# A change to a kernel

A Trainium2 kernel in Tile. Each change is traced through the code before it is run; then its result is given, and at the end why.

## The inputs

From the reference program:

~~~python
D_MODEL = 1024
BATCH = 1
SEQ = 1024
DEPTH = 1
HG_EXPAND = 128
HG_HEADS = D_MODEL // HG_EXPAND
HG_DK = HG_EXPAND
HG_DV = D_MODEL // HG_HEADS
HG_QK = HG_HEADS * HG_DK
HG_WIDTH = HG_HEADS * HG_DV
HG_CHUNK = 64
RET_HEADS = D_MODEL // 256
RET_DK = D_MODEL // RET_HEADS
RET_DV = 2 * RET_DK
RET_QK = RET_HEADS * RET_DK
RET_WIDTH = RET_HEADS * RET_DV
RET_CHUNK = 128
ROPE_BASE = 10000.0
D_FF = 4 * D_MODEL
DEEPNORM_ALPHA = (2 * DEPTH) ** 0.25
DEEPNORM_BETA = (8 * DEPTH) ** -0.25
LN_EPS = 1e-5
HEAD_NORM_EPS = 1e-6
ADA_SCALE = 0.1
IN_SIZES = (HG_QK, HG_QK, HG_WIDTH, HG_WIDTH,
            RET_QK, RET_QK, RET_WIDTH, RET_WIDTH,
            D_MODEL, D_MODEL)
IN_WIDTH = sum(IN_SIZES)
kernel_name = "hgrn2_retention_gated_hybrid_deepnorm_adaln"
_drawn_inputs = setup_inputs
def setup_inputs(seed: int = 0) -> dict:
    key = jax.random.key(seed)
    ks = jax.random.split(key, 20)
    f32 = jnp.float32
    def nrm(k, shape, scale):
        return jax.random.normal(k, shape, f32) * scale
    x = nrm(ks[0], (BATCH, SEQ, D_MODEL), 1.0)
    c = nrm(ks[1], (BATCH, D_MODEL), 1.0)
    positions = jnp.broadcast_to(jnp.arange(SEQ, dtype=jnp.int32), (BATCH, SEQ))
    lb_logits = nrm(ks[2], (DEPTH, HG_QK), 0.5)
    w_ada = nrm(ks[3], (DEPTH, D_MODEL, 6 * D_MODEL), ADA_SCALE * D_MODEL ** -0.5)
    b_ada = nrm(ks[4], (DEPTH, 6 * D_MODEL), 0.01)
    w_in = nrm(ks[5], (DEPTH, D_MODEL, IN_WIDTH), D_MODEL ** -0.5)
    w_pa = nrm(ks[6], (DEPTH, HG_WIDTH, D_MODEL), HG_WIDTH ** -0.5)
    w_pb = nrm(ks[7], (DEPTH, RET_WIDTH, D_MODEL), RET_WIDTH ** -0.5)
    w_o = nrm(ks[8], (DEPTH, D_MODEL, D_MODEL), DEEPNORM_BETA * D_MODEL ** -0.5)
    ln1_g = 1.0 + nrm(ks[9], (DEPTH, D_MODEL), 0.02)
    ln1_b = nrm(ks[10], (DEPTH, D_MODEL), 0.02)
    w_up = nrm(ks[11], (DEPTH, D_MODEL, D_FF), D_MODEL ** -0.5)
    b_up = nrm(ks[12], (DEPTH, D_FF), 0.02)
    w_down = nrm(ks[13], (DEPTH, D_FF, D_MODEL), DEEPNORM_BETA * D_FF ** -0.5)
    b_down = nrm(ks[14], (DEPTH, D_MODEL), 0.02)
    ln2_g = 1.0 + nrm(ks[15], (DEPTH, D_MODEL), 0.02)
    ln2_b = nrm(ks[16], (DEPTH, D_MODEL), 0.02)
    return {"x": x, "c": c, "positions": positions, "lb_logits": lb_logits,
            "w_ada": w_ada, "b_ada": b_ada, "w_in": w_in, "w_pa": w_pa, "w_pb": w_pb,
            "w_o": w_o, "ln1_g": ln1_g, "ln1_b": ln1_b, "w_up": w_up, "b_up": b_up,
            "w_down": w_down, "b_down": b_down, "ln2_g": ln2_g, "ln2_b": ln2_b}
def setup_inputs(seed=0):
    import zlib
    import numpy as np
    out = dict(_drawn_inputs(seed))
    spreads = {}
    factors = {'b_ada': 4.632,
     'ln1_g': 2.721,
     'ln1_b': 2.771,
     'b_up': 4.681,
     'b_down': 18.06,
     'ln2_g': 8.215,
     'ln2_b': 8.181}
    for name, (base, spread) in spreads.items():
        noise = np.random.default_rng([zlib.crc32(name.encode()), seed]).standard_normal(out[name].shape)
        drawn = base * np.exp(spread * noise) if base else spread * noise
        out[name] = __import__('jax').numpy.asarray(drawn.astype(out[name].dtype))
    for name, factor in factors.items():
        out[name] = (out[name] * factor).astype(out[name].dtype)
    return out
~~~

## The kernel

This version passes the check below. Parts that the changes do not touch are left out, as marked.

~~~python
import math
from contextlib import ExitStack
from itertools import chain, islice
import numpy as np
import concourse.bass as bass
import concourse.tile as tile
from concourse import mybir
F32 = mybir.dt.float32
F32R = mybir.dt.float32r
I32 = mybir.dt.int32
U8 = mybir.dt.uint8
AF = mybir.ActivationFunctionType
# ... lines 13 to 15 left out
P = 128
# ... lines 17 to 19 left out
HH = 8
RH = 4
# ... lines 22 to 26 left out
C_HQ, C_HF, C_HI, C_HG = 0, 1024, 2048, 3072
# ... lines 28 to 30 left out
N_ROWS = 112
S_SHIFT1, S_SCALE1, S_GATE1, S_SHIFT2, S_SCALE2, S_GATE2 = range(6)
K_ID, K_CAUSAL, K_THETA, K_VSC, K_OSC = 0, 128, 256, 257, 289
N_CONST = 321
DOWN_TAIL = 8
# ... lines 36 to 46 stand in the diff
    c = np.zeros((P, N_CONST), np.float32)
    c[:, K_ID:K_ID + P] = np.eye(P, dtype=np.float32)
    j = np.arange(P)[:, None]
    i = np.arange(P)[None, :]
    c[:, K_CAUSAL:K_CAUSAL + P] = (i >= j).astype(np.float32)
# ... lines 52 to 54 left out
    lg = np.log1p(-np.exp2(np.float32(-5.0) - np.arange(RH, dtype=np.float32))).astype(np.float32)
    for h in range(RH):
# ... lines 57 to 64 left out
    for n, s in enumerate(H_SIZES):
        half, quad = j // s % 4, j // (4 * s) == r // (2 * s)
        for i, f in enumerate((r // s % 2 * 2, 1, 0)):
            o = P + 64 + 384 * n + 128 * i
            m[:, o:o + 64] = m[:, o + 64:o + 128] = (half == f) & quad
    return c, m
def weave(a, b, na, nb):
    da = db = False
    ia = ib = 0
    while not (da and db):
        if not da and (db or ia * nb <= ib * na):
            ia += 1
            da = next(a, a) is a
        elif not db:
            ib += 1
            db = next(b, b) is b
def mix(*parts):
    order = sorted((a + (b - a) * (i + 0.5) / n, j) for j, (g, n, a, b) in enumerate(parts) for i in range(n))
    for _, j in order:
        next(parts[j][0], None)
def drain(g):
    for _ in g:
        pass
LINE = 256
class Pool:
    def __init__(self, pool):
        self.pool = pool
    def tile(self, shape, dtype=F32, **kw):
        n, size = math.prod(shape[1:]), 1 if dtype == U8 else 4
        full = -(-n * size // LINE) * LINE // size
        if full == n:
            return self.pool.tile(list(shape), dtype, **kw)
        t = self.pool.tile([shape[0], full], dtype, **kw)[:, :n]
        return t if len(shape) == 2 else t.rearrange("p (a b) -> p a b", a=shape[1])
class Trunk:
# ... lines 100 to 115 stand in the diff
    def pool(self, name, side=None, stack=None, **kw):
        p = (stack or self.ctx).enter_context(self.tc.tile_pool(name=name, bufs=1, side=side, **kw))
        return p if kw else Pool(p)
    def ps(self, tag, shape=(P, 512)):
        bufs = {"d": 3, "a": 2, "b": 1, "c": 2}[tag]
        t = self.psum.tile([P, 512], F32, tag="ps_" + tag, bufs=bufs, name=self.uid("ps" + tag))
        return t[:shape[0], :shape[1]]
    def e2(self, dt=F32):
        return self.xp.tile([P, 512], dt, tag="e", bufs=N_SMALL, name=self.uid("e"))
    def e4(self, dt=F32):
        return self.xp.tile([P, T], dt, tag="fk", bufs=4, name=self.uid("fk"))
    def ut(self, dt=F32R, k=4):
        t = self.up.tile([P, 2048], dt, tag="U", bufs=N_LARGE, name=self.uid("U"))
        return t.rearrange("p (k t) -> p k t", k=k)
    def ublk(self, k, half):
        hi, lo = self.cb[("B11", "B12", "B21", "B22")[2 * (k // 4) + half]]
        return hi[:, k % 4], lo[:, k % 4]
    def split(self, hi, lo, src):
        self.nc.scalar.activation(hi, src, AF.Copy)
        self.nc.vector.tensor_tensor(lo, src, hi.bitcast(F32), op=ALU.subtract)
# ... lines 136 to 142 left out
    def spec_T(self, w, r0, c0, key, place=("w", "w")):
        tiles = []
        for t in (0, 1):
            ops = []
            for i in (0, 1):
                src = (lambda a, t=t: a[:, :, t * P:(t + 1) * P])
                ops.append(((lambda d, i=i: d.rearrange("p (k c) -> p k c", k=8)[:, 4 * i:4 * i + 4, :]), i, src))
# ... lines 150 to 153 left out
    def in_turn(self, a, b):
        (pa, ta), (pb, tb) = a, b
        tb = [(key, place, [(d, i + len(pa), s) for d, i, s in ops]) for key, place, ops in tb]
        return pa + pb, [ta[0], tb[0], ta[1], tb[1]]
    def specs_S(self, groups):
        V = self.nc.vector
# ... lines 160 to 188 left out
        V = self.nc.vector
# ... lines 190 to 303 left out
    def dense_T(self, wh, wl, half, rhs=None, tag="d"):
        rhs = rhs or self.ublk
        pd = self.ps(tag)
# ... lines 307 to 317 left out
        V = self.nc.vector
# ... lines 319 to 340 left out
    def et(self):
        return self.ev.tile([P, 512], F32, tag="e", bufs=self.e_bufs, name=self.uid("e"))
# ... lines 343 to 346 left out
    def seven(self, groups):
        V = self.nc.vector
        Z = self.ps("c")
        self.product(Z, groups[0][0], "A12", "B21", True)
        for g, (key, use) in enumerate(groups):
# ... lines 352 to 355 left out
            X = self.ps("d")
# ... lines 357 to 359 left out
            Y = self.ps("a")
# ... lines 361 to 376 left out
    def seven_rows(self, groups):
        V = self.nc.vector
# ... lines 379 to 394 left out
        for g, (key, use) in enumerate(groups):
            x1 = [self.keep(b) for b in Z]
            X = four("dddb")
# ... lines 398 to 400 left out
            Y = Z
# ... lines 402 to 421 left out
    def use_rows(self, dst, silu):
        def use(m, half, tt, src, bank):
            n = 4 * half + tt
            t = src
            if silu:
                t = self.et()
                self.nc.scalar.activation(t, src, AF.Sigmoid)
                self.nc.vector.tensor_tensor(t, t, src, op=ALU.mult)
            elif bank:
                t = self.keep(src)
            self.nc.gpsimd.dma_start(dst[m][n * P:n * P + P, :], t)
        return use
    def consts(self):
# ... lines 435 to 456 left out
        sg = self.small[:, 24:32]
        nc.scalar.activation(sg, c, AF.Sigmoid)
        self.cond = self.small[:, 32:40]
        nc.vector.tensor_tensor(self.cond, c, sg, op=ALU.mult)
# ... lines 461 to 480 left out
        self.lb = self.small[:, 56:64]
        nc.vector.tensor_tensor(self.lb, e, e, op=ALU.subtract)
        self.omlb = self.small[:, 64:72]
# ... lines 484 to 496 left out
    def start(self):
# ... lines 498 to 539 left out
        def turn(k, hf):
# ... lines 541 to 546 left out
            nc.scalar.activation(u, pt, AF.Identity,
                                 scale=self.mod[:, S_SCALE1 * 8 + k:S_SCALE1 * 8 + k + 1],
                                 bias=self.mod[:, S_SHIFT1 * 8 + k:S_SHIFT1 * 8 + k + 1])
# ... lines 550 to 556 left out
        banks = [[self.ps("d"), self.ps("d")], [self.ps("d"), self.ps("a")], [self.ps("a"), self.ps("b")]]
        ada(1)
        done = 1
        for k in range(KT):
# ... lines 561 to 563 left out
            for hf in (0, 1):
# ... lines 565 to 568 left out
                for (wh, wl), bk in zip(wt, banks):
                    self.mm3(bk[hf], wh[:, k], wl[:, k], *self.ublk(k, hf), k == 0, False)
            if k >= 4 and k < 7:
                next(combos)
        for j, ((wh, wl), bk) in enumerate(zip(wt, banks)):
# ... lines 574 to 579 left out
        return banks, combos
    def start_end(self, banks, combos):
        nc = self.nc
        nc.gpsimd.dma_start(self.mask8, self.i["k_mask"])
        for m in range(4):
            if m == 3:
                wh, wl = self.W(("gb", 1, 1))
                banks.append([])
            for hf in (0, 1):
                if m == 3:
                    banks[3].append(self.dense_T(wh, wl, hf))
                sg = self.wp.tile([P, 512], F32, tag="gate", bufs=2, name=self.uid("gate"))
                nc.scalar.activation(sg, banks[m][hf], AF.Sigmoid)
                nc.gpsimd.dma_start(self.gb_d[m][:, hf * 512:hf * 512 + 512], sg)
        drain(combos)
    def use_gate(self, dst, silu):
        def use(m, half, src, bank):
            nc = self.nc
            t = self.et()
            nc.scalar.activation(t, src, AF.Sigmoid)
            if silu:
# ... lines 601 to 606 stand in the diff
            if m == 0:
                kept[half] = src
                return
            V = self.nc.vector
            sl = slice(half * 512, half * 512 + 512)
            pe, po = kept[half], src
            cos, sin = self.cos[:, sl], self.sin[:, sl]
            t = [self.et() for _ in range(3)]
            V.tensor_tensor(t[0], pe, cos, op=ALU.mult)
            V.tensor_tensor(t[1], pe, sin, op=ALU.mult)
            V.tensor_tensor(t[2], po, sin, op=ALU.mult)
            V.tensor_tensor(t[0], t[0], t[2], op=ALU.subtract)
            V.tensor_tensor(pe, po, cos, op=ALU.mult)
            V.tensor_tensor(t[1], t[1], pe, op=ALU.add)
            for e in (0, 1):
                self.nc.gpsimd.dma_start(dst[e * P:(e + 1) * P, sl], t[e])
        return use
    def reload(self):
        t = self.ut(F32)
        self.nc.sync.dma_start(t.rearrange("p k t -> p (k t)"), self.b12_d)
        yield from self.combine("B12", t)
    def h_dense(self, p):
        self.hst[p] = [dict(), dict()]
        self.h_values(p)
        for hd in (0, 1):
            for what in ("hq", "hf"):
# ... lines 633 to 640 stand in the diff
        s = self.hst[p][hd]
        wh, wl = self.W((what, p, hd))
        if what == "hq":
            s["q"] = self.hq[hd]
        elif what == "hf":
            s["f"], s["k"] = self.e4(), self.e4()
        for hf in (0, 1):
            sl = slice(hf * 512, hf * 512 + 512)
            pd = self.dense_T(wh, wl, hf)
            if what == "hf":
                nc.scalar.activation(s["f"][:, sl], pd, AF.Sigmoid)
                nc.scalar.activation(s["k"][:, sl], pd, AF.Sigmoid, scale=-1.0)
                nc.scalar.activation(s["f"][:, sl], s["f"][:, sl], AF.Identity,
                                     scale=self.omlb[:, h:h + 1], bias=self.lb[:, h:h + 1])
            else:
                sg = self.e2()
                nc.scalar.activation(sg, pd, AF.Sigmoid)
                pr, sr = (a.rearrange("p (b two) -> p two b", two=2) for a in (pd, sg))
                nc.vector.scalar_tensor_tensor(s["q"][:, 0:2, hf * 256:hf * 256 + 256], pr, self.omlb[:, h:h + 1], sr,
                                               op0=ALU.mult, op1=ALU.mult)
            yield
    def h_values(self, p):
        v = self.hv[p % 2]
        self.hst[p][0]["v"] = self.hst[p][1]["v"] = v
        c0 = p % 2 * 256
        self.nc.sync.dma_start(v, self.hi_d[p // 2][:, c0:c0 + 256].rearrange("(t p) c -> p t c", p=P))
    def h_rec(self, p, hd):
        nc = self.nc
        h = 2 * p + hd
        s = self.hst[p][hd]
        q, f, k, v = s["q"], s["f"], s["k"], s["v"]
        S = [self.hS[(2 * h + hf) % len(self.hS)] for hf in (0, 1)]
        V = nc.vector
        fv = f.rearrange("p (b two) -> p two b", two=2)
# ... lines 675 to 687 left out
        X = self.hX
# ... lines 689 to 695 left out
        for ln, sz in enumerate(H_SIZES):
            B = T // (4 * sz)
# ... lines 698 to 709 left out
            for bk in range(4):
# ... lines 711 to 726 left out
                for j, (dst, src) in enumerate(((Sv[:, :, 1::2], pv[:, :, 0, 0::2]), (Sv[:, :, 2:4], pv[:, :, :, 1]),
                                                (Sv[:, :, 2:4], pv[:, :, 1, 0::2]))):
                    o = P + 64 + 384 * ln + 128 * j
                    V.copy_predicated(dst, self.mask8[:, o:o + 128].rearrange("p (b two s) -> p b two s", two=2, s=sz), src)
# ... lines 731 to 739 left out
        for hf in (0, 1):
            g = self.e2()
            nc.sync.dma_start(g, self.hg_d[h][:, hf * 512:hf * 512 + 512])
            pb = self.ps("b")
            for c in range(4):
                cs = slice(hf * 512 + c * P, hf * 512 + c * P + P)
                nc.tensor.transpose(pb[:, c * P:(c + 1) * P], k[:, cs], self.ident)
            kt = self.e2()
            nc.scalar.activation(kt, pb, AF.Copy)
            ob, sq = (self.e2().rearrange("p (c e) -> p c e", c=4) for _ in (0, 1))
            ms = self.xp.tile([P, 4], F32, tag="ms", bufs=2, name=self.uid("ms"))
            for c in range(4):
                n = 4 * hf + c
                cs = slice(n * P, n * P + P)
                vn = v[:, n, hd * P:(hd + 1) * P]
# ... lines 755 to 758 left out
                nc.scalar.activation(ob[:, c, :], po, AF.Copy)
                nc.scalar.activation(sq[:, c, :], ob[:, c, :], AF.Square, accum_out=ms[:, c:c + 1])
                if n < 7:
# ... lines 762 to 765 left out
                        nc.vector.tensor_copy(ns, pu)
                    else:
                        nc.vector.scalar_tensor_tensor(ns, state, Dt[:, n:n + 1], pu, op0=ALU.mult, op1=ALU.add)
                    state = ns
                yield
# ... lines 771 to 784 stand in the diff
        for c in range(4):
            r = nc.tensor.transpose(pb[:, c * P:(c + 1) * P], ob[:, c, :], self.ident)
            if c == 0:
                self.tc.keep_in_program_order(r)
# ... lines 789 to 801 stand in the diff
        for m in ms:
            wh, wl = self.W((what, m // 2, m % 2))
            for hf in (0, 1):
                pd = self.dense_T(wh, wl, hf)
                sg = self.e2()
                nc.scalar.activation(sg, pd, AF.Sigmoid)
                nc.gpsimd.dma_start(dst[m][:, hf * 512:hf * 512 + 512], sg)
                yield
    def h_merge(self):
        nc = self.nc
        o = []
        for e in range(KT):
            t = self.wr.tile([P, 1024], F32, tag="raw", bufs=4, name=self.uid("ohr"))
            nc.sync.dma_start(t, self.oh_d[e])
            o.append(self.ut(k=2))
            self.split(o[e][:, 0], o[e][:, 1], t)
        yield
        rhs = lambda k, half: (o[k][:, 0, half * 512:half * 512 + 512], o[k][:, 1, half * 512:half * 512 + 512])
        for m in range(KT):
            wh, wl = self.W(("pa", m // 2, m % 2))
            for hf in (0, 1):
                sl = slice(hf * 512, hf * 512 + 512)
                sg = self.e2()
                nc.sync.dma_start(sg, self.ga_d[m][:, sl])
                pd = self.dense_T(wh, wl, hf, rhs)
                nc.vector.tensor_tensor(sg, pd, sg, op=ALU.mult)
                nc.gpsimd.dma_start(self.y1_d[m][:, sl], sg)
# ... lines 829 to 831 left out
        V = nc.vector
# ... lines 833 to 878 left out
    def r_qk(self, h):
        nc, V = self.nc, self.nc.vector
# ... lines 881 to 883 left out
        for hf in (0, 1):
            sl = slice(hf * 512, hf * 512 + 512)
# ... lines 886 to 895 left out
            for cp in (0, 1):
                pb = self.ps("a")
                for c in (0, 1):
                    for e in (0, 1):
                        cc = 2 * cp + c
                        nc.tensor.transpose(pb[:, c * 256 + e * P:c * 256 + (e + 1) * P], k[e][:, cc * P:(cc + 1) * P], self.ident)
                n = 2 * hf + cp
                self.split(nh[:, n], nl[:, n], pb)
# ... lines 904 to 906 left out
    def r_scores(self, h, q, k):
# ... lines 908 to 910 left out
        for c in range(4):
            cs = slice(c * P, (c + 1) * P)
# ... lines 913 to 917 left out
        sf = self.e2().rearrange("p (c i) -> p c i", c=4)
        nc.vector.tensor_tensor(sf, pa.rearrange("p (c i) -> p c i", c=4),
                                self.cst[:, K_CAUSAL:K_CAUSAL + P].unsqueeze(1).to_broadcast([P, 4, P]), op=ALU.mult)
        sh, sl = (self.e2(F32R).rearrange("p (c i) -> p c i", c=4) for _ in (0, 1))
        self.split(sh, sl, sf)
        self.rst[h].setdefault("s", []).append((sh, sl))
    def behind(self, a, b):
        self.tc.add_manual_dep(a.ins, b.ins.name, mybir.DependencyInfo(mybir.DependencyClass.NoSync, mybir.DependencyReason.DATA),
                               reason="accumulation groups of one bank in turn")
    def r_v(self, h, n):
        nc = self.nc
        hi, lo = self.e2(F32R), self.e2(F32R)
        t = lo.bitcast(F32)
        nc.sync.dma_start(t, self.v_d[h][n * P:n * P + P, :])
        sc = self.cst[:, K_VSC + h * 8 + n:K_VSC + h * 8 + n + 1]
# ... lines 933 to 943 stand in the diff
        of = [a[:, n] for a in (self.ut(F32), self.ut(F32)) for n in range(4)]
        G = [self.ps(banks[0]), self.ps(banks[1])]
        gs = None
        for n in range(8):
            g = self.e2()
            nc.sync.dma_start(g, self.rg_d[h][n * P:n * P + P, :])
            if n < 7:
                v.append(self.r_v(h, n + 1))
            vh, vl = v[n]
            hf, c = n // 4, n % 4
            cs = slice(c * P, (c + 1) * P)
            ns = None
# ... lines 956 to 967 stand in the diff
            sh, sl = st["s"][hf]
            pairs = [(sh[:, c, :], vh), (sl[:, c, :], vh), (sh[:, c, :], vl)]
            if n > 0:
                for e in (0, 1):
                    qh, ql = st["q"][hf][e]
                    gh, gl = gs[e]
                    pairs += [(qh[:, cs], gh), (ql[:, cs], gh), (qh[:, cs], gl)]
            for i, (l, r) in enumerate(pairs):
                mm(po, l, r, start=i == 0, stop=i == len(pairs) - 1)
# ... lines 977 to 993 stand in the diff
        b6, mv, rs = stat[:, 0:6], stat[:, 8:10], stat[:, 12:13]
        V.bn_stats(b6, of)
        V.bn_aggr(mv, b6)
        V.tensor_scalar(rs, mv[:, 1:2], HEAD_EPS, None, op0=ALU.add)
# ... lines 998 to 1004 stand in the diff
        for e in range(4):
            nc.tensor.transpose(pb[:, e * P:(e + 1) * P], of[:, e * P:(e + 1) * P], self.ident)
        ot = self.e2().rearrange("p (e t) -> p e t", e=4)
        nc.scalar.activation(ot, pb.rearrange("p (e t) -> p e t", e=4), AF.Copy)
        nc.gpsimd.dma_start(self.or_d[h].rearrange("(e p) t -> p e t", p=P)[:, :, n * P:(n + 1) * P], ot)
    def ada_sum(self, sec, g):
        raws = self.W(("ada", sec, g), ahead=4)
        acc = self.e2()[:, :256] if self.ap is None else self.ap.tile([P, 256], F32, tag="adacc", bufs=4, name=self.uid("acc"))
# ... lines 1013 to 1015 left out
    def ada_sums(self):
        pr = None
        for n, (acc, sec, g) in enumerate(self.acc):
            if n % 2 == 0:
                pr = self.ps("a")
            pn = pr[:, n % 2 * 256:n % 2 * 256 + 256]
# ... lines 1022 to 1026 left out
    def ada_row(self, acc, sec, g, pr):
        nc = self.nc
        nc.tensor.matmul(pr, self.ones, acc, start=True, stop=True)
        br = (self.et() if self.ap else self.e2())[:1, :256]
        nc.sync.dma_start(br, self.i["b_ada"][0:1, sec * D + 256 * g:sec * D + 256 * g + 256])
        nc.vector.scalar_tensor_tensor(br, pr, 1.0, br, op0=ALU.add, op1=ALU.add)
        nc.gpsimd.dma_start(self.g_d[sec][0:1, 256 * g:256 * g + 256], br)
    def r_merge_in(self, h, e):
        t = self.wr.tile([P, T], F32, tag="raw", bufs=4, name=self.uid("onr"))
        self.nc.sync.dma_start(t, self.or_d[h][e * P:(e + 1) * P, :])
        o = self.ut(k=2)
        self.split(o[:, 0], o[:, 1], t)
        return o[:, 0], o[:, 1]
    def r_merge_acc(self, h, mp, os, halves, key, ahead):
        nc, V = self.nc, self.nc.vector
        wh, wl = self.W(key, k=4, ahead=ahead)
        for j in (0, 1):
            m = 2 * mp + j
            ms = slice(j * P, (j + 1) * P)
            for hf in halves:
                sl = slice(hf * 512, hf * 512 + 512)
                if h == RH - 1:
                    gb = self.e2()
# ... lines 1050 to 1062 stand in the diff
                V.tensor_tensor(ya, ya, pd, op=ALU.add)
# ... lines 1064 to 1073 stand in the diff
        return t
    def norm_stats(self, stat):
        nc, V = self.nc, self.nc.vector
        mv, rs = stat[:, 16:18], stat[:, 20:21]
        V.bn_aggr(mv, stat[:, 0:12].rearrange("p (c s) -> p c s", c=2))
        V.tensor_scalar(rs, mv[:, 1:2], LN_EPS, None, op0=ALU.add)
        nc.gpsimd.tensor_tensor(rs, rs, self.mhalf[:, :1], op=ALU.pow)
        return mv, rs
    def out_proj(self):
        nc, V, i = self.nc, self.nc.vector, self.i
# ... lines 1084 to 1092 left out
        def coefs():
            AB = op.tile([P, 16], F32, name="u2AB")
            A, B = AB[:, 0:8], AB[:, 8:16]
            V.tensor_tensor(A, self.cols[:, B_G1:B_G1 + 8], s2, op=ALU.mult)
            V.tensor_tensor(B, self.cols[:, B_B1:B_B1 + 8], s2, op=ALU.mult)
            V.tensor_tensor(B, B, h2, op=ALU.add)
# ... lines 1099 to 1101 left out
            for j in range(2):
                js = slice(j * 512, j * 512 + 512)
# ... lines 1104 to 1108 left out
                V.scalar_tensor_tensor(RB[:, js], RB[:, js], ALPHA, t0, op0=ALU.mult, op1=ALU.add)
            return A, B, RA, RB
        def y_parts(t):
            yh = self.wp.tile([P, 8, P], F32R, tag="wh", bufs=3, name=self.uid("yh"))
            yl = self.wp.tile([P, 8, P], F32R, tag="wl", bufs=3, name=self.uid("yl"))
            for q in (0, 1):
                ks = slice(4 * q, 4 * q + 4)
                self.split(yh[:, ks], yl[:, ks], self.y[t // 4][q][:, :, t % 4 * P:t % 4 * P + P])
            return yh, yl
        ys = y_parts(0)
        for t in range(8):
            yh, yl = ys
            if t < 7:
                ys = y_parts(t + 1)
# ... lines 1123 to 1125 left out
            for ch in (0, 1):
                cs = slice(ch * 512, ch * 512 + 512)
# ... lines 1128 to 1131 left out
                V.scalar_tensor_tensor(z[:, cs], xt[:, cs], ALPHA, z[:, cs], op0=ALU.mult, op1=ALU.add)
                V.bn_stats(stat[:, 6 * ch:6 * ch + 6], z[:, cs])
            mv, rs = self.norm_stats(stat)
            nm = stat[:, 24:25]
            V.scalar_tensor_tensor(nm, mv[:, 0:1], -1.0, rs, op0=ALU.mult, op1=ALU.mult)
# ... lines 1137 to 1149 stand in the diff
        hf, tl = t // 4, t % 4
        ts = slice(tl * P, (tl + 1) * P)
        if tl == 0:
            for q in (0, 1):
                self.u2f[f"B{q + 1}{hf + 1}"] = self.ut(F32)
        for q in (0, 1):
            pt = self.ps("a")
            for k in range(4):
                nc.tensor.transpose(pt[:, k * P:(k + 1) * P], z[:, (4 * q + k) * P:(4 * q + k + 1) * P], self.ident)
            for k in range(4):
                kk = 4 * q + k
                nc.scalar.activation(self.u2f[f"B{q + 1}{hf + 1}"][:, k, ts], pt[:, k * P:(k + 1) * P], AF.Identity,
                                     scale=A[:, kk:kk + 1], bias=B[:, kk:kk + 1])
        zp = self.op.tile([P, D], F32, tag="zp", bufs=1, name=self.uid("zp"))
        V.tensor_tensor(zp, z, RA, op=ALU.mult)
        V.tensor_tensor(zp, zp, RB, op=ALU.add)
        nc.gpsimd.dma_start(self.z2_d[t], zp)
        if t == 3:
            self.u2 = self.second_parts(0)
        elif t > 3:
            next(self.u2, None)
    def second_parts(self, hf):
        for q in (0, 1):
            b = f"B{q + 1}{hf + 1}"
            yield from self.combine(b, self.u2f[b])
    def keep_h(self, j, name, t):
        self.nc.gpsimd.dma_start(self.h_d[j][name], t)
    def use_square(self, j, tile, last):
        V = self.nc.vector
        h = {}
        def use(m, half, src, bank):
            nc = self.nc
            i = 2 * j + m
            t = tile() if bank else src
            nc.scalar.activation(t, src, AF.Relu, bias=self.cols[:, B_UP + i:B_UP + i + 1])
            nc.scalar.activation(t, t, AF.Square)
            h[(half, m)] = t
            name = f"L{half + 1}{m + 1}"
            if name != "L21":
                self.keep_h(j, name, t)
            if name == "L21":
                h["S3"] = tile()
                V.tensor_tensor(h["S3"], h[(0, 0)], t, op=ALU.subtract)
                self.keep_h(j, "S3", h["S3"])
            elif name == "L22":
                s1, s2 = h[(1, 0)], tile()
                V.tensor_tensor(s1, s1, t, op=ALU.add)
                self.keep_h(j, "S1", s1)
                V.tensor_tensor(s2, s1, h[(0, 0)], op=ALU.subtract)
                self.keep_h(j, "S2", s2)
                h["S2"] = s2
            if (m, half) == last:
                s4 = tile()
                V.tensor_tensor(s4, h[(0, 1)], h["S2"], op=ALU.subtract)
                self.keep_h(j, "S4", s4)
# ... lines 1205 to 1207 left out
    def up_plain(self):
        wt = [self.W(("up", 0, t)) for t in (0, 1)]
        use = self.use_square(0, self.rt, (1, 1))
        for half in (0, 1):
            for m in (0, 1):
                use(m, half, self.dense_T(*wt[m], half), True)
    def down_seven(self):
        nc, V, i = self.nc, self.nc.vector, self.i
        fp = self.fp
        banks = {"Y": [self.ps(c) for c in "aacc"], "X": [self.ps(c) for c in "dddb"]}
# ... lines 1218 to 1231 left out
        def prepare(n):
# ... lines 1233 to 1240 left out
            if right == "R21":
                src = r[0][:, 1]
            elif right == "R11":
                src = r[0][:, 0]
            elif right == "T1":
                src = self.t1 = tmp()
                V.tensor_tensor(src, r[0][:, 512:], r[0][:, :512], op=ALU.subtract)
            elif right == "T2":
                src = T2[j]
                V.tensor_tensor(src, r[1], self.t1, op=ALU.subtract)
            elif right == "R22":
                src = r[0][:, 512:]
                V.tensor_tensor(T2[j], r[0][:, :512], T2[j], op=ALU.subtract)
            elif right == "T3":
                src = tmp()
                V.tensor_tensor(src, r[0][:, 1], r[0][:, 0], op=ALU.subtract)
            else:
                src = T2[j]
# ... lines 1259 to 1262 left out
        def multiply(n, tts, last):
            s, j, p = seq[n]
            bank, first = stages[s][p][2:]
# ... lines 1266 to 1274 left out
        def first_part(t, cs, bank=None):
# ... lines 1276 to 1281 left out
        def second_part(t):
            mv, rs = self.norm_stats(stats[:, t])
# ... lines 1284 to 1286 left out
                V.scalar_tensor_tensor(z, z, rs, consts["lb"][:, cs], op0=ALU.mult, op1=ALU.add)
# ... lines 1288 to 1290 left out
        def add(bank, t, cs):
# ... lines 1292 to 1297 left out
        later = []
        for n, (s, j, p) in enumerate(seq):
# ... lines 1300 to 1304 left out
            if later:
                later.pop(0)()
            if s == 4 and j >= J - DOWN_TAIL:
                if j == J - 1:
                    for tt in range(4):
                        for m in range(n - DOWN_TAIL + 1, n + 1):
                            multiply(m, (tt,), True)
                        first_part(4 + tt, lo, banks["X"][tt])
# ... lines 1313 to 1317 left out
            for tt in range(4):
                X, Y = banks["X"][tt], banks["Y"][tt]
                if (s, p) == (0, 0):
                    keep(Y, tt, lo)
                elif (s, p) == (0, 1):
                    add(X, tt, lo)
                    later.append(lambda tt=tt: first_part(tt, lo))
# ... lines 1325 to 1328 left out
                elif s == 2:
                    add(X, 4 + tt, up)
                    later.append(lambda tt=tt: first_part(4 + tt, up))
                elif s == 3:
                    add(Y, tt, up)
                    later.append(lambda tt=tt: first_part(tt, up))
            if s == 3:
                later += [lambda tt=tt: second_part(tt) for tt in range(4)]
def build(ctx, tc, ins, out):
# ... lines 1338 to 1341 left out
    k.wr = k.pool("raw", "left")
    k.psum = k.pool("psum", space=PSUM)
    k.dp = k.pool("dram", space=DRAM)
    dt = lambda name, n, rows=P: [k.dp.tile([rows, T], F32, name=f"{name}{j}") for j in range(n)]
    k.oh_d, k.hg_d = dt("oh_d", HH), dt("hg_d", HH)
# ... lines 1347 to 1357 stand in the diff
    w_in = ins["w_in"]
    light = []
    for j in range(4):
        light.append((("hg", j), C_HG + 256 * j, k.use_gate(lambda m, j=j: k.hg_d[2 * j + m], True)))
        light.append((("ga", j), C_GA + 256 * j, k.use_gate(lambda m, j=j: k.ga_d[2 * j + m], False)))
    kept = light[:3]
    del light[:3]
    for h in range(RH):
        kept.append((("rq", h), C_RQ + 256 * h, k.use_turned(k.rq_d[h])))
# ... lines 1367 to 1376 stand in the diff
        c0 = s * D + 256 * g
# ... lines 1378 to 1391 stand in the diff
                    plain.append(k.spec_1(ins["w_o"][kk * P:(kk + 1) * P, :], ("wo", kk), "R" if kk == 6 else "w" if kk == 7 else "U"))
    plain.append(k.spec_T(ins["w_up"], 0, 0, ("up", 0)))
    ups = [(("up", j), k.use_square(j, k.rt, (1, 0))) for j in range(1, 16)]
    rest = k.specs_S([(ins["w_up"], 256 * key[1], key, False) for key, _ in ups])
    wd = ins["w_down"]
    two = lambda j, cs: wd[256 * j:256 * j + 256, cs].rearrange("(k p) c -> p k c", p=P)
    lo, up = slice(0, 512), slice(512, 1024)
    for st in range(4):
        for j in range(FT // 2):
            pcs = {0: [two(j, lo)],
                   1: [wd[256 * j:256 * j + P, :], wd[256 * j + P:256 * j + 256, up]],
                   2: [two(j, up)],
# ... lines 1404 to 1408 left out
    sevens = k.specs_R([(w_in, {"hi": C_HI, "rv": C_RV, "rg": C_RG}[key[0]] + 1024 * key[1], key) for key, _ in rows],
                       [(ADA_AT[j], spec) for j, spec in enumerate(ada)])
    sevens += k.specs_S([(w_in, c0, key, key[0] in ("rq", "rk")) for key, c0, _ in kept])
    k.build_stream([first, sevens, plain, rest], {("gb", 2, 0): 1})
    with ExitStack() as sb:
        with ExitStack() as sx:
            k.wp = k.pool("w0", "left", sx)
            with ExitStack() as s:
                k.st = k.pool("start", "right", s)
                begun = k.start()
            k.sp = k.pool("s", "right", sb)
            k.w_phase = 1
            k.start_end(*begun)
        with ExitStack() as se:
# ... lines 1423 to 1428 left out
            with ExitStack() as sa:
                k.ap = k.pool("ada", "left", sa)
                for n, _ in enumerate(k.seven_rows(rows)):
                    if n in ROT_AT:
                        next(turns)
            weave(k.seven([(key, use) for key, _, use in kept]), turns, 12, 2)
    k.hst, k.rst = {}, {}
# ... lines 1436 to 1438 left out
    with ExitStack() as s:
        k.xp = k.pool("x", "right", s)
        k.ap = None
        drain(k.reload())
        weave(k.gate_proj("gb", k.gb_d, range(4, KT)), k.r_head(0), 8, 12)
        X = k.ut(F32)
        k.hS = [X[:, j].rearrange("p (c i) -> p c i", c=4) for j in range(4)]
        for t in k.hS:
            tc.nc.gpsimd.memset(t, 0.0)
        k.hX = k.ut(F32, 2)
        hq = [k.up.tile([P, 2048], F32, tag="U", bufs=N_LARGE, name=f"hq{j}") for j in (0, 1)]
        k.hq = [t[:, :1536].rearrange("p (w b) -> p w b", w=3) for t in hq]
        k.hD = [t[:, 1536:] for t in hq]
# ... lines 1452 to 1474 stand in the diff
                    final = hv == (1,) and mp == 3
# ... lines 1476 to 1482 stand in the diff
                        k.wo.append(k.W(("wo", 4 * hv[0] + mp), k=1, ahead=0 if final else 2))
    if True:
        k.u2f = {}
        with ExitStack() as s:
            k.op = k.pool("op", "right", s)
            k.out_proj()
    with ExitStack() as sh:
# ... lines 1490 to 1492 left out
        drain(k.second_parts(1))
        k.up_plain()
        parts = k.combos(k.u2f, k.tp)
        for _ in range(4):
            next(parts)
        sw.close()
        k.hp = k.pool("hparts", "left")
        with ExitStack() as se:
# ... lines 1501 to 1503 left out
            next(body)
            for _ in range(3):
                next(parts)
            next(body)
            drain(parts)
            drain(body)
# ... lines 1510 to 1513 left out
def kernel(**inputs):
    import concourse.bacc as bacc
    from concourse.bass_utils import run_bass_kernel_spmd
# ... lines 1517 to 1536 left out
~~~

## The check

Each version is built for the chip and then run in the instruction-level simulator with its race detector on. The run must end, and the outputs must be finite and agree with the reference within bounds. A version can fail by a data race, a semaphore race, a deadlock, NaN or inf, wrong values, a read of memory that it has not written, or a refusal by the build. The simulator fills memory that was never written with NaN and refuses most reads of bytes that still belong to an earlier tile. Tile gives a tile its slot at its first write; tiles of one tag take their slots in the order in which the code first writes them, while other ready work may be reordered; a deadlock over slots is found when the kernel is built. The race detector takes semaphore waits and drains, with what follows from them, as order. Queue order serves between TensorE's matmuls and transposes, except in the row-tile case below; on another engine it does not order a compute instruction's write after an earlier compute instruction's read, whatever the distance. It also counts as data races, when nothing orders them, two engines on one PSUM bank and 32-partition quadrant, reads included; two matmuls from different row tiles of one tiling mode into one bank and quadrant; and two Pool instructions in which different Q7 cores both read or both write the same 16 partitions, the cores being counted from each operand's start partition. A wait on an engine's compute instruction covers its earlier compute instructions. Most reads of SBUF or PSUM bytes last written under another tensor's name are refused, padding included.

## Change 1, to the kernel above

~~~diff
--- before.py
+++ after.py
@@ -36,11 +36,13 @@
 N_LARGE = 14
 H_SIZES = (2, 8, 32)
 N_MASK = P + 64 + 3 * 384
-ADA_WITH = (1, 2)
+ADA_WITH = {2: (0, 1, 2, 3)}
 ADA_AT = (3, 5, 7, 9, 20, 22, 24, 26, 40, 43, 58, 61)
 ROT_AT = (13, 17, 21)
 N_SMALL = 15
-PB_END, R1_N, R1_AT = 36, 5, 20
+H7 = 2
+REC_0, H_LOAD = 42, 6
+MIX = (44, 78, 116)
 ADA_ORDER = [(s, g) for s in (S_GATE2, S_GATE1, S_SCALE2, S_SHIFT2) for g in range(4)]
 H_DEFER = (6, 8)
 def constants():
@@ -100,16 +102,17 @@
     def __init__(self, ctx, tc, ins, out):
         self.ctx, self.tc, self.nc, self.i, self.out = ctx, tc, tc.nc, ins, out
         self.n = 0
-        self.pend = []
+        self.pend = {"h": [], "r": [], "z": []}
         self.acc = []
         self.cb = {}
-    def later(self, steps, fn):
-        self.pend.append([steps, fn])
-    def tick(self, flush=False):
-        for p in self.pend:
+    def later(self, q, steps, fn):
+        self.pend[q].append([steps, fn])
+    def tick(self, q, flush=False):
+        pend = self.pend[q]
+        for p in pend:
             p[0] -= 1
-        while self.pend and (flush or self.pend[0][0] <= 0):
-            self.pend.pop(0)[1]()
+        while pend and (flush or pend[0][0] <= 0):
+            pend.pop(0)[1]()
     def uid(self, s):
         self.n += 1
         return f"{s}_{self.n}"
@@ -601,6 +604,29 @@
                 nc.vector.tensor_tensor(t, t, src, op=ALU.mult)
             nc.gpsimd.dma_start(dst(m)[:, half * 512:half * 512 + 512], t)
         return use
+    def use_query(self, p):
+        def use(m, half, src, bank):
+            nc = self.nc
+            h = 2 * p + m
+            sg, t = self.et(), self.et()
+            nc.scalar.activation(sg, src, AF.Sigmoid)
+            pr, sr = (a.rearrange("p (b two) -> p two b", two=2) for a in (src, sg))
+            tv = t.rearrange("p (two b) -> p two b", two=2)
+            nc.vector.scalar_tensor_tensor(tv, pr, self.omlb[:, h:h + 1], sr, op0=ALU.mult, op1=ALU.mult)
+            nc.gpsimd.dma_start(self.q_d[h].rearrange("p (w b) -> p w b", w=2)[:, :, half * 256:half * 256 + 256], tv)
+        return use
+    def use_forget(self, p):
+        def use(m, half, src, bank):
+            nc = self.nc
+            h = 2 * p + m
+            sl = slice(half * 512, half * 512 + 512)
+            f, t = self.et(), self.et()
+            nc.scalar.activation(f, src, AF.Sigmoid)
+            nc.scalar.activation(t, src, AF.Sigmoid, scale=-1.0)
+            nc.scalar.activation(f, f, AF.Identity, scale=self.omlb[:, h:h + 1], bias=self.lb[:, h:h + 1])
+            nc.gpsimd.dma_start(self.f_d[h][:, sl], f)
+            nc.gpsimd.dma_start(self.k_d[h][:, sl], t)
+        return use
     def use_turned(self, dst):
         kept = {}
         def use(m, half, src, bank):
@@ -633,8 +659,19 @@
                 yield from self.h_cols(p, what, hd)
     def h_fill(self, begun):
         yield from begun
-        for p in range(1, 4):
+        for p in range(1, H7):
             yield from self.h_dense(p)
+    def h_load(self, p, hd):
+        nc = self.nc
+        if hd == 0:
+            self.hst[p] = [dict(), dict()]
+            self.h_values(p)
+        h = 2 * p + hd
+        s = self.hst[p][hd]
+        s["q"], s["f"], s["k"] = self.hq[hd], self.e4(), self.e4()
+        nc.sync.dma_start(s["q"][:, 0:2], self.q_d[h].rearrange("p (w b) -> p w b", w=2))
+        nc.sync.dma_start(s["f"], self.f_d[h])
+        nc.sync.dma_start(s["k"], self.k_d[h])
     def h_cols(self, p, what, hd):
         nc = self.nc
         h = 2 * p + hd
@@ -771,14 +808,14 @@
             nc.vector.tensor_scalar(ms, ms, 1.0 / P, HEAD_EPS, op0=ALU.mult, op1=ALU.add)
             rs = self.xp.tile([P, 4], F32, tag="rs", bufs=2, name=self.uid("rs"))
             nc.gpsimd.tensor_tensor(rs, ms, self.mhalf[:, :4], op=ALU.pow)
-            self.later(2, lambda ob=ob, rs=rs, hf=hf, g=g: self.h_scale(p, h, hf, ob, rs, g))
+            self.later("h", 2, lambda ob=ob, rs=rs, hf=hf, g=g: self.h_scale(p, h, hf, ob, rs, g))
             yield
     def h_scale(self, p, h, hf, ob, rs, g):
         for c in range(4):
             r = self.nc.scalar.activation(ob[:, c, :], ob[:, c, :], AF.Copy, scale=rs[:, c:c + 1])
             if c == 0:
                 self.tc.keep_in_program_order(r)
-        self.later(H_DEFER[p // 3] - 2, lambda: self.h_out(h, hf, ob, g))
+        self.later("h", H_DEFER[p // 3] - 2, lambda: self.h_out(h, hf, ob, g))
     def h_out(self, h, hf, ob, g):
         nc = self.nc
         pb = self.ps("b")
@@ -789,13 +826,16 @@
         ot = self.e2()
         nc.vector.tensor_tensor(ot, pb, g, op=ALU.mult)
         nc.gpsimd.dma_start(self.oh_d[h][:, hf * 512:hf * 512 + 512], ot)
-    def h_pair_rec(self, p, heads=(0, 1)):
-        for hd in heads:
-            for _ in self.h_rec(p, hd):
-                self.tick()
+    def h_pair_rec(self, p):
+        for hd in (0, 1):
+            for n, _ in enumerate(self.h_rec(p, hd)):
+                self.tick("h")
+                h = 2 * p + hd + 1
+                if n == H_LOAD and 2 * H7 <= h < HH:
+                    self.h_load(h // 2, h % 2)
                 yield
-        while heads[-1] == 1 and p == 3 and self.pend:
-            self.tick()
+        while p == 3 and self.pend["h"]:
+            self.tick("h")
             yield
     def gate_proj(self, what, dst, ms):
         nc = self.nc
@@ -933,11 +973,11 @@
         nc.scalar.activation(hi, t, AF.Copy, scale=sc)
         nc.vector.scalar_tensor_tensor(lo, t, sc, hi.bitcast(F32), op0=ALU.mult, op1=ALU.subtract)
         return hi, lo
-    def r_head(self, h, banks="ccb"):
+    def r_head(self, h, banks="ccb", large=False):
         nc, V = self.nc, self.nc.vector
         v = [self.r_v(h, 0)]
         for _ in self.r_qk(h):
-            self.tick()
+            self.tick("r")
             yield
         st = self.rst[h]
         mm = nc.tensor.matmul
@@ -956,12 +996,16 @@
             if n < 7:
                 kh, kl = st["kn"][n // 2]
                 ns = []
+                gu = self.ut() if large else None
                 for e in (0, 1):
                     es = slice(e * P, (e + 1) * P)
                     for i, (l, r) in enumerate(((kh, vh), (kl, vh), (kh, vl))):
                         mm(G[e], l[:, n % 2, es], r, start=n == 0 and i == 0, stop=i == 2, skip_group_check=n > 0)
-                    gg = self.e4(F32R)
-                    gh, gl = gg[:, :512], gg[:, 512:]
+                    if large:
+                        gh, gl = gu[:, 2 * e], gu[:, 2 * e + 1]
+                    else:
+                        gg = self.e4(F32R)
+                        gh, gl = gg[:, :512], gg[:, 512:]
                     self.split(gh, gl, G[e])
                     ns.append((gh, gl))
             po = self.ps(banks[2])
@@ -977,17 +1021,17 @@
             gs = ns
             nc.scalar.activation(of[n], po, AF.Copy, scale=self.cst[:, K_OSC + h * 8 + n:K_OSC + h * 8 + n + 1])
             self.r_norm(h, n, of[n], g)
-            self.tick()
-            yield
-    def r_heads(self):
-        for h in range(2, RH):
-            yield from self.r_head(h)
-        while self.pend:
-            self.tick()
+            self.tick("r")
+            yield
+    def r_heads(self, *heads, **kw):
+        for h in heads:
+            yield from self.r_head(h, **kw)
+        while self.pend["r"]:
+            self.tick("r")
             yield
     def r_fill(self):
         yield from self.h_merge()
-        self.os = [self.r_merge_in(1, e) for e in range(4)]
+        self.os = [self.r_merge_in(2, e) for e in range(4)]
     def r_norm(self, h, n, of, g):
         nc, V = self.nc, self.nc.vector
         stat = self.xp.tile([P, 16], F32, tag="stat", bufs=2, name=self.uid("stat"))
@@ -998,7 +1042,7 @@
         nc.gpsimd.tensor_tensor(rs, rs, self.mhalf[:, :1], op=ALU.pow)
         V.scalar_tensor_tensor(of, of, mv[:, 0:1], g, op0=ALU.subtract, op1=ALU.mult)
         nc.scalar.activation(of, of, AF.Copy, scale=rs)
-        self.later(3, lambda: self.r_out(h, n, of))
+        self.later("r", 3, lambda: self.r_out(h, n, of))
     def r_out(self, h, n, of):
         nc = self.nc
         pb = self.ps("a")
@@ -1050,13 +1094,20 @@
                     nc.sync.dma_start(gb, self.gb_d[m][:, sl])
                     y1 = self.e2()
                     nc.sync.dma_start(y1, self.y1_d[m][:, sl])
+                ys = slice(m % 4 * 512, m % 4 * 512 + 512)
+                if h == 1:
+                    t = self.e2()
+                    nc.sync.dma_start(t, self.yb_d[0][hf][m // 4][:, ys])
                 pd = self.ps("d")
                 for e in range(4):
                     self.mm3(pd, wh[:, e, ms], wl[:, e, ms], os[e][0][:, sl], os[e][1][:, sl], e == 0, e == 3)
-                if h == 0:
-                    t = self.e2()
-                    nc.scalar.activation(t, pd, AF.Copy)
-                    nc.gpsimd.dma_start(self.yb_d[hf][m // 4][:, m % 4 * 512:m % 4 * 512 + 512], t)
+                if h < 2:
+                    if h == 0:
+                        t = self.e2()
+                        nc.scalar.activation(t, pd, AF.Copy)
+                    else:
+                        V.tensor_tensor(t, t, pd, op=ALU.add)
+                    nc.gpsimd.dma_start(self.yb_d[h][hf][m // 4][:, ys], t)
                     yield
                     continue
                 ya = self.y[hf][m // 4][:, m % 4]
@@ -1064,10 +1115,10 @@
                 if h == RH - 1:
                     V.tensor_tensor(ya, ya, gb, op=ALU.mult)
                     nc.gpsimd.tensor_tensor(ya, ya, y1, op=ALU.add)
-    def r_first(self):
-        os = [self.r_merge_in(0, e) for e in range(4)]
+    def r_first(self, h):
+        os = [self.r_merge_in(h, e) for e in range(4)]
         for mp in range(4):
-            yield from self.r_merge_acc(0, mp, os, (0, 1), ("pb", 0, mp, 0), 2)
+            yield from self.r_merge_acc(h, mp, os, (0, 1), ("pb", h, mp, 0), 2)
     def row(self, pool, ap, tag):
         t = pool.tile([P, D], F32, tag=tag, bufs=1, name=self.uid(tag))
         self.nc.sync.dma_start(t, ap.to_broadcast([P, D]))
@@ -1137,13 +1188,13 @@
             nc.scalar.activation(z, z, AF.Identity, scale=rs, bias=nm)
             if t < 6:
                 x_rows(t + 2)
-            self.tick()
+            self.tick("z")
             if t == 0:
                 cf = coefs()
-            self.later(1, lambda t=t, z=z: self.out_second(t, z, *cf))
+            self.later("z", 1, lambda t=t, z=z: self.out_second(t, z, *cf))
             if t == 6:
                 self._split_to(self.w_next + 1)
-        self.tick(True)
+        self.tick("z", True)
         drain(self.u2)
     def out_second(self, t, z, A, B, RA, RB):
         nc, V = self.nc, self.nc.vector
@@ -1347,11 +1398,12 @@
     k.v_d, k.rg_d = ([k.dp.tile([T, 512], F32, name=f"{c}_d{h}") for h in range(RH)] for c in ("v", "rg"))
     k.hi_d = [k.dp.tile([T, 512], F32, name=f"hi_d{h}") for h in (0, 1)]
     k.or_d = dt("or_d", RH, 512)
+    k.q_d, k.f_d, k.k_d = dt("q_d", HH), dt("f_d", HH), dt("k_d", HH)
     k.rq_d, k.rk_d = dt("rq_d", RH, 256), dt("rk_d", RH, 256)
     k.ga_d, k.gb_d, k.y1_d = dt("ga_d", KT), dt("gb_d", KT), dt("y1_d", KT)
     k.h_d = [{c: k.dp.tile([P, 512], F32, name=f"h_d{j}{c}") for c in ("L11", "L12", "L22", "S1", "S2", "S3", "S4")}
              for j in range(FT // 2)]
-    k.yb_d = [[k.dp.tile([P, 2048], F32, name=f"yb_d{a}{b}") for b in (0, 1)] for a in (0, 1)]
+    k.yb_d = [[[k.dp.tile([P, 2048], F32, name=f"yb_d{h}{a}{b}") for b in (0, 1)] for a in (0, 1)] for h in (0, 1)]
     k.b12_d = k.dp.tile([P, 2048], F32, name="b12_d")
     k.z2_d = [k.dp.tile([P, D], F32, name=f"z2_d{t}") for t in range(8)]
     k.g_d = {s: k.dp.tile([1, D], F32, name=f"g_d{s}") for s in (S_GATE1, S_GATE2)}
@@ -1367,10 +1419,13 @@
         if h < RH - 1:
             kept.append(light.pop(0))
         kept.append((("rk", h), C_RK + 256 * h, k.use_turned(k.rk_d[h])))
+    for p in range(H7, 4):
+        kept.append((("hq", p), C_HQ + 256 * p, k.use_query(p)))
+        kept.append((("hf", p), C_HF + 256 * p, k.use_forget(p)))
     kept += light
     first = [k.spec_T(w_in, 0, C_GB + 256 * m, ("gb", m)) for m in (0, 1)]
     plain = [k.spec_T(w_in, 0, C_GB + 256 * m, ("gb", m), ("U" if m == 2 else "w", "w")) for m in (2, 3)]
-    for p in range(4):
+    for p in range(H7):
         plain.append(k.in_turn(*(k.spec_T(w_in, 0, c0 + 256 * p, (c, p)) for c, c0 in (("hq", C_HQ), ("hf", C_HF)))))
     ada = []
     for s, g in ADA_ORDER:
@@ -1378,14 +1433,14 @@
         pcs = [ins["w_ada"][512 * i:512 * i + 512, c0:c0 + 256].rearrange("(k p) c -> p k c", p=P) for i in (0, 1)]
         ada.append((pcs, [(("ada", s, g), "raw", None)]))
     for h in range(RH):
-        if h == 1:
+        if h == 2:
             for m in range(4):
                 plain.append(k.spec_T(ins["w_pa"], 0, 256 * m, ("pa", m)))
         for hv in (0, 1) if h == RH - 1 else (0,):
             for mp in range(4):
                 w = ins["w_pb"][512 * h:512 * h + 512, 256 * mp:256 * mp + 256].rearrange("(k p) c -> p k c", p=P)
                 plain.append(k.spec_1(w, ("pb", h, mp, hv)))
-                if h in ADA_WITH and mp % 2 == 1:
+                if mp in ADA_WITH.get(h, ()):
                     plain.append(ada.pop())
                 if h == RH - 1:
                     kk = 4 * hv + mp
@@ -1452,23 +1507,22 @@
         k.hv = [k.ut(F32, 8) for _ in (0, 1)]
         begun = k.h_dense(0)
         for _ in range(6):
-            k.tick()
+            k.tick("r")
             next(begun)
         rec = (x for p in range(4) for x in k.h_pair_rec(p))
-        weave(k.h_fill(begun), islice(rec, 123), 26, 123)
-        pb, r1 = k.r_first(), k.r_head(1)
-        for _ in range(2):
-            next(pb)
-        mix((rec, 31, 0, 31), (pb, 14, 0, PB_END), (r1, R1_N, R1_AT, 36))
+        weave(k.h_fill(begun), islice(rec, REC_0), 10, REC_0)
+        pb0, r1, pb1 = k.r_first(0), k.r_heads(1, banks="ddd", large=True), k.r_first(1)
+        n = 154 - REC_0
+        mix((rec, n, 0, n), (pb0, 16, 0, MIX[0]), (r1, 4, MIX[0] - 8, MIX[0]), (r1, 11, MIX[0], MIX[1]), (pb1, 16, MIX[1], MIX[2]))
         drain(rec)
-        drain(pb)
-        weave(k.r_fill(), chain(r1, k.r_heads()), 17, 34)
+        drain(pb1)
+        weave(k.r_fill(), k.r_heads(2, 3), 17, 27)
         k.wo = []
         k.y = [[k.ut(F32) for _ in (0, 1)] for _ in (0, 1)]
         for a in (0, 1):
             for b in (0, 1):
-                tc.nc.sync.dma_start(k.y[a][b].rearrange("p k t -> p (k t)"), k.yb_d[a][b])
-        for h in range(1, RH):
+                tc.nc.sync.dma_start(k.y[a][b].rearrange("p k t -> p (k t)"), k.yb_d[1][a][b])
+        for h in range(2, RH):
             os, k.os = k.os, []
             for hv in ((0,), (1,)) if h == RH - 1 else ((0, 1),):
                 for mp in range(4):
@@ -1476,7 +1530,7 @@
                     drain(k.r_merge_acc(h, mp, os, hv, ("pb", h, mp, hv[0]), 0 if final else 2))
                     if h < RH - 1:
                         k.os.append(k.r_merge_in(h + 1, mp))
-                    if h in ADA_WITH and mp % 2 == 1:
+                    if mp in ADA_WITH.get(h, ()):
                         k.ada_sum(*k.w_tiles[k.w_next][1][1:])
                         k.ada_sums()
                     if h == RH - 1:
~~~

### Trace

1. Hunks in order:
- Constants: `ADA_WITH` becomes a dict; `H7 = 2`, `REC_0, H_LOAD = 42, 6` and `MIX` are added.
- `later`/`tick`: one deferral list becomes three ("h", "r", "z").
- `use_query`, `use_forget`: tag "e" tiles from `et`, written to new DRAM tiles `q_d`, `f_d`, `k_d`.
- `h_fill`: dense work for pair 1 only. `h_load`: DMAs into `hq`, tag "fk" and `hv`.
- `h_pair_rec`: calls `h_load` at n == 6.
- `r_head(large)`: the states split from `G` go from tag "fk" to tag "U"; `banks="ddd"`.
- `r_merge_acc`: h == 1 adds `yb_d[0]` and writes `yb_d[1]`; `r_first(h)`.
- `build`: new DRAM tiles, regrouped weight stream, new interleaving.

2. Deferral queues. `self.later("r", 3, ...)` follows each `r_norm`, and a `tick("r")` comes in the same step, so after n = 7 the count is 2. For head 0 the six `k.tick("r")` calls empty the list. For `r_heads` two further yields do it. The "h" list is ticked only by `rec`, and its `p == 3` loop drains it. "z" is flushed by `tick("z", True)`. No callback is left behind.

3. New columns. `tv` is [P,2,256], and `pr` and `sr` have that shape, split by parity. The destination view "p (w b)" with w = 2 takes columns `half*256`..+256 of each 512. The old code wrote `s["q"][:, 0:2, hf * 256:...]` with the same formula. `use_forget` repeats the three activations of `h_cols`. If `src` is PSUM, only one input of the VectorE instruction is PSUM, as the Trainium skill requires. Both halves and both heads of p = 2, 3 are covered, so `h_load` reads only written bytes.

4. `h_load` timing. At p=1, hd=1, h is 4: `hst[2]` is made, `hv[0]` is refilled (last used by pair 0), and `hq[0]` is refilled (last used by head 2). At p=2, hd=0, h is 5, and `hq[1]` was head 3's. At p=2, hd=1, h is 6, with `hv[1]` from pair 1. At p=3, hd=1, h is 8, and the test stops it. Each buffer's last readers precede in code order, so Tile supplies the waits. Tag "fk" has four slots: the previous head's two can be released before the new two are needed.

5. Is pair 1 dense in time? `weave(..., 10, 42)`: two steps finish pair 0, then eight cover pair 1. Its head 0 is complete at ia = 6, reached near ib = 21, and head 1 at ia = 10, near ib = 38. Recurrence of pair 1 starts after two heads. A head has ten yields in its last loop plus hidden ones; a total close to 154 suggests about 18, so head 2 starts near step 37 and head 3 near 55. Producers come first.

6. Does pair 1's query overwrite `hq` while head 0 or 1 still needs it? The write to `hq[0]` is at ia = 3: 2·42 ≤ 10·ib gives ib = 9; the old weave gave 2·123 ≤ 26·ib, ib = 10. For `hq[1]`, ia = 7: ib = 26 against 29, about eight steps into head 1 against eleven. The printed output loop reads `k`, `v`, `ob` and `state`; the lines that read `q` are left out. The old passing order shows that no read comes past about the tenth step, and with about eight yields before the output loop the ladder is probably over by then. This does not close on printed lines, and it remains an exposure to wrong values.

7. Interleaving. `pb0` has 4·2·2 = 16 yields and gets 16 steps before 44. `r1` gets 4 steps in 36..44 and 11 in 44..78. `r_head` yields 12 if `r_qk` yields 4 (the 8:12 weave of head 0 agrees), plus two for the flush, so the 15th call ends it. `pb1` starts after 78, so all of `or_d[1]` is written in code order before `r_merge_in(1, e)` reads it. `pb1` reads `yb_d[0]`, written by all 16 `pb0` steps.

8. Slots of tag "U" (14). Held by the recurrence: `X`, `hX`, two `hq`, two `hv` = 6. `pb0` adds 4 operands. `nh`/`nl` cover [P,4,512], so are probably 2, and the query parts may be 2 more: 14 in 36..44. After 44: 6 + 4 + two `of` + two live `gu` = 14. `pb1`'s 4 come after `r1`. A third `gu` waits only for states whose readers have no later tile in front of them. The total fits, if the hidden allocations are as their shapes suggest.

9. Tag "e" (15 slots) and banks. Among the tiles that wait for a later "e" tile are four score parts, the next `r_v` pair, and at most two (g, ob) pairs: 10. `sf` also waits, for `sh` and `sl` right after it; most of the rest release by themselves. Bank tag "d" has three slots: two `G` and one `po`; `po` is freed by its Copy activation. `pb0` has ended before `G` opens and `pb1` begins after. No cycle appears.

10. Accumulation in `G`. Each has its own bank, its first matmul starts at n = 0, i = 0, and no other group shares the bank. `gu[:, 2 * e]` is [P,512] in F32R, as was `gg[:, :512]`.

11. Weight stream. It holds hq/hf 0 and 1, pb 0, pb 1, pa, then pb 2 with one ada after each mp, then pb 3. Consumption is `r_first(0)`, `r_first(1)`, `h_merge`, then h = 2 with `mp in ADA_WITH.get(h, ())`: identical. The ada count stays four. With `ahead=4` two ada items may be loaded early, perhaps four "raw" slots, but `ada_sum` reads only its own tiles and frees them without a later raw tile.

12. Fill: `r_fill` does `r_merge_in(2, e)` on its 18th call, if `h_merge` has 17 yields: 17·27 ≤ 17·ib gives ib = 27. Heads 2 and 3 need 24 + 2 yields, so `or_d[2]` is complete. `k.y` is loaded from `yb_d[1]`, the sum of heads 0 and 1, and the loop starts at 2. The sum holds.

13. Forecast: a pass. The riskiest new access is the earlier `hq` write of step 6, which no printed line closes; next is the exact fit of "U", where a hidden extra tile could mean a build deadlock, if its wait closes a cycle. The new DRAM handoffs close by the matching views in `use_query` and `h_load`.

Verdict before the run: it passes the check (chance of passing: 69 in 100).

### Result

The version passed the check.

## Why change 1 passed

A near version produced NaN or inf:

~~~text
NonfiniteError: or_d0_99 has 32768 nan elements, 25%
~~~

From that version to this one:

~~~diff
--- before.py
+++ after.py
@@ -1024,7 +1024,7 @@
             self.tick("r")
             yield
-    def r_heads(self):
-        for h in range(2, RH):
-            yield from self.r_head(h)
+    def r_heads(self, *heads, **kw):
+        for h in heads:
+            yield from self.r_head(h, **kw)
         while self.pend["r"]:
             self.tick("r")
@@ -1508,16 +1508,14 @@
         begun = k.h_dense(0)
         for _ in range(6):
+            k.tick("r")
             next(begun)
         rec = (x for p in range(4) for x in k.h_pair_rec(p))
         weave(k.h_fill(begun), islice(rec, REC_0), 10, REC_0)
-        pb0, r1, pb1 = k.r_first(0), k.r_head(1, "ddd", True), k.r_first(1)
+        pb0, r1, pb1 = k.r_first(0), k.r_heads(1, banks="ddd", large=True), k.r_first(1)
         n = 154 - REC_0
-        mix((rec, n, 0, n), (pb0, 16, 0, MIX[0]), (r1, 4, MIX[0] - 8, MIX[0]), (r1, 8, MIX[0], MIX[1]), (pb1, 16, MIX[1], MIX[2]))
+        mix((rec, n, 0, n), (pb0, 16, 0, MIX[0]), (r1, 4, MIX[0] - 8, MIX[0]), (r1, 11, MIX[0], MIX[1]), (pb1, 16, MIX[1], MIX[2]))
         drain(rec)
-        drain(r1)
-        while k.pend["r"]:
-            k.tick("r")
         drain(pb1)
-        weave(k.r_fill(), k.r_heads(), 17, 27)
+        weave(k.r_fill(), k.r_heads(2, 3), 17, 27)
         k.wo = []
         k.y = [[k.ut(F32) for _ in (0, 1)] for _ in (0, 1)]
~~~

The easiest break was the hand-over of a retention head's last token blocks. `self.later("r", 3, ...)` defers each `r_out`. A `k.tick("r")` follows in the same step, so after n = 7 blocks 6 and 7 still wait with counts 1 and 2. `r_first(0)` then opens with `r_merge_in(0, e)`, which reads `or_d[0]`. The line that keeps this right is `k.tick("r")` in `for _ in range(6):`, whose first two calls run both callbacks.

The near version left that line out, and its separate "r" list was next ticked only when `r1` began, at 36 in `mix`; `pb0` reads from 0. The message fits by count: one read covers 128 by 1024 = 131072 elements, and two 128 by 128 blocks are 32768, 25%.

Head 1 had the same gap there: the `while k.pend["r"]` flush stood after the `mix` that also holds all of `pb1` (not run). Now `r_heads(1, ...)` flushes itself within its 4 + 11 calls, before `pb1` starts at 78.

In the older passing kernel one shared list protected head 0, through `k.tick()` in that loop. The rule comes from the code and the check: DRAM that has not been written at the read is NaN.

On a chip. No chip run of this version is shown, and a pass in the simulator leaves that open.

The trace in hindsight. The forecast was right. Step 2 decided it: counts left after n = 7, emptied by the six `k.tick("r")` calls. Step 7 did the same for head 1: 12 yields, two flush yields, end on the 15th of 4 + 11 calls. Steps 5 to 9, 11 and 12 rested partly on left-out lines: the `q` readers and the earlier yields in `h_rec`, the yields and "U" tiles of `r_qk`, `W`, and the end of `h_merge`. The pass settles, for the check, the doubts of steps 6 and 8: the earlier `hq` write gave no wrong values, and the "U" slots gave no build deadlock.

To carry over. When a change splits one list of deferred callbacks into several, count the callbacks left when each producer ends, and find the ticks of that same list that run them before the first read of what they write.
